# Double-buffering the PSUM output of the seven intra-group decay levels in the GLA head, with the vector engine's level steps reordered to match

A Trainium2 kernel in raw Bass, reviewed for correctness before it was run.

## The reference

~~~python
import jax, jax.numpy as jnp
from jax import lax
import numpy as np
D_MODEL = 1024
BATCH = 1
SEQ = 1024
DEPTH = 2
DEC_BATCH = 1
DEC_SEQ = 32
PAST_LEN = 512
CHUNK = 64
N_A = DEPTH // 2
N_B = DEPTH - N_A
GLA_HEADS = 4
GLA_DK = D_MODEL // 2 // GLA_HEADS
GLA_DV = D_MODEL // GLA_HEADS
GLA_GATE_RANK = 16
GLA_TAU = 16.0
MLA_HEADS = 8
NOPE_DIM = 128
ROPE_DIM = 64
V_DIM = 128
Q_RANK = 512
KV_RANK = 256
ROPE_THETA = 10000.0
Q_BLOCK = 128
D_FF = 2816
CONV_W = 3
EPS = 1e-6
kernel_name = "yoco_gla_mla_convglu_stream_step"
def rmsnorm(x, g):
    xf = x.astype(jnp.float32)
    y = xf * lax.rsqrt(jnp.mean(xf * xf, axis=-1, keepdims=True) + EPS)
    return (y * g.astype(jnp.float32)).astype(x.dtype)
def rope(x, pos):
    half = ROPE_DIM // 2
    inv = ROPE_THETA ** (-jnp.arange(half, dtype=jnp.float32) * 2.0 / ROPE_DIM)
    ang = pos.astype(jnp.float32)[:, None] * inv[None, :]
    shp = (ang.shape[0],) + (1,) * (x.ndim - 3) + (half,)
    cos, sin = jnp.cos(ang).reshape(shp), jnp.sin(ang).reshape(shp)
    xf = x.astype(jnp.float32)
    x1, x2 = xf[..., :half], xf[..., half:]
    return jnp.concatenate([x1 * cos - x2 * sin, x1 * sin + x2 * cos], axis=-1).astype(x.dtype)
def causal_dwconv(u, prev, w, b):
    L = u.shape[1]
    full = jnp.concatenate([prev.astype(u.dtype), u], axis=1)
    out = b + sum(full[:, i:i + L] * w[i] for i in range(CONV_W))
    return out, full[:, -(CONV_W - 1):]
def conv_glu(h, prev, w_in, conv_w, conv_b, w_out):
    g, u = jnp.split(h @ w_in, [D_FF], axis=-1)
    gc, new_prev = causal_dwconv(g, prev, conv_w, conv_b)
    return (jax.nn.gelu(gc, approximate=False) * u) @ w_out, new_prev
def gla_chunk_step(S, inp):
    q, k, v, log_a = inp
    L = q.shape[2]
    b = jnp.cumsum(log_a, axis=2)
    causal = jnp.tril(jnp.ones((L, L), dtype=bool))[:, :, None]
    diff = b[:, :, :, None, :] - b[:, :, None, :, :]
    decay = jnp.exp(jnp.where(causal, diff, -jnp.inf))
    scores = jnp.sum(q[:, :, :, None, :] * k[:, :, None, :, :] * decay, axis=-1)
    o = jnp.einsum('bhij,bhjv->bhiv', scores, v) + jnp.einsum('bhid,bhdv->bhiv', q * jnp.exp(b), S)
    b_last = b[:, :, -1:, :]
    S_new = jnp.exp(b_last[:, :, 0, :])[..., None] * S + jnp.einsum('bhjd,bhjv->bhdv', k * jnp.exp(b_last - b), v)
    return S_new, o
def gla_mixer(h, S0, w_in, w_a1, w_a2, b_a, out_norm, w_out):
    B, L, _ = h.shape
    dk, dv = GLA_HEADS * GLA_DK, GLA_HEADS * GLA_DV
    q, k, v, r = jnp.split(h @ w_in, [dk, 2 * dk, 2 * dk + dv], axis=-1)
    log_a = jax.nn.log_sigmoid(((h @ w_a1) @ w_a2 + b_a).astype(jnp.float32)) / GLA_TAU
    def heads(t, d):
        return t.reshape(B, L, GLA_HEADS, d).transpose(0, 2, 1, 3).astype(jnp.float32)
    c = min(CHUNK, L)
    n = L // c
    def chunks(t):
        return t.reshape(B, GLA_HEADS, n, c, t.shape[-1]).transpose(2, 0, 1, 3, 4)
    xs = (chunks(heads(q, GLA_DK) * GLA_DK ** -0.5), chunks(heads(k, GLA_DK)),
          chunks(heads(v, GLA_DV)), chunks(heads(log_a, GLA_DK)))
    S, o = lax.scan(gla_chunk_step, S0.astype(jnp.float32), xs)
    o = o.transpose(1, 0, 3, 2, 4).reshape(B, L, GLA_HEADS, GLA_DV)
    o = rmsnorm(o, out_norm).reshape(B, L, dv).astype(h.dtype) * jax.nn.silu(r)
    return o @ w_out, S.astype(S0.dtype)
def mla_shared_kv(s, pos, past_ckv, past_kpe, kv_stream_norm, w_mla_dkv, mla_kv_norm,
                  mla_kp_norm, w_mla_ukv, mla_kn_norm):
    h = rmsnorm(s, kv_stream_norm)
    ckv, kpe = jnp.split(h @ w_mla_dkv, [KV_RANK], axis=-1)
    ckv = rmsnorm(ckv, mla_kv_norm)
    kpe = rope(rmsnorm(kpe, mla_kp_norm), pos)
    if past_ckv is None:
        all_ckv, all_kpe, k_pos = ckv, kpe, pos
    else:
        all_ckv = jnp.concatenate([past_ckv.astype(ckv.dtype), ckv], axis=1)
        all_kpe = jnp.concatenate([past_kpe.astype(kpe.dtype), kpe], axis=1)
        k_pos = jnp.arange(past_ckv.shape[1] + s.shape[1], dtype=jnp.int32)
    B, T, _ = all_ckv.shape
    kv = (all_ckv @ w_mla_ukv).reshape(B, T, MLA_HEADS, NOPE_DIM + V_DIM)
    k_nope = rmsnorm(kv[..., :NOPE_DIM], mla_kn_norm)
    v = kv[..., NOPE_DIM:]
    return ckv, kpe, k_nope, all_kpe, v, k_pos
def mla_attend(q_nope, q_pe, q_pos, k_nope, k_pe, v, k_pos):
    B, Lq = q_nope.shape[:2]
    scale = (NOPE_DIM + ROPE_DIM) ** -0.5
    k_chunk = k_pos // CHUNK
    def block(args):
        qn, qp, qpos = args
        s = (jnp.einsum('bqhd,bkhd->bhqk', qn, k_nope, preferred_element_type=jnp.float32)
             + jnp.einsum('bqhd,bkd->bhqk', qp, k_pe, preferred_element_type=jnp.float32)) * scale
        mask = k_chunk[None, :] <= (qpos // CHUNK)[:, None]
        p = jax.nn.softmax(jnp.where(mask, s, -jnp.inf), axis=-1)
        return jnp.einsum('bhqk,bkhd->bqhd', p.astype(v.dtype), v)
    if Lq > Q_BLOCK and Lq % Q_BLOCK == 0:
        n = Lq // Q_BLOCK
        def qb(t):
            return t.reshape((B, n, Q_BLOCK) + t.shape[2:]).swapaxes(0, 1)
        o = lax.map(block, (qb(q_nope), qb(q_pe), q_pos.reshape(n, Q_BLOCK)))
        return o.swapaxes(0, 1).reshape(B, Lq, MLA_HEADS, V_DIM)
    return block((q_nope, q_pe, q_pos))
def mla_layer(h, pos, k_nope, k_pe, v, k_pos, w_dq, q_norm, w_uq, qn_norm, qp_norm, w_out):
    B, L, _ = h.shape
    cq = rmsnorm(h @ w_dq, q_norm)
    q = (cq @ w_uq).reshape(B, L, MLA_HEADS, NOPE_DIM + ROPE_DIM)
    q_nope = rmsnorm(q[..., :NOPE_DIM], qn_norm)
    q_pe = rope(rmsnorm(q[..., NOPE_DIM:], qp_norm), pos)
    o = mla_attend(q_nope, q_pe, pos, k_nope, k_pe, v, k_pos)
    return o.reshape(B, L, MLA_HEADS * V_DIM) @ w_out
def run_trunk(x, pos, gla_S0, ffn_prev0, past_ckv, past_kpe,
              norm_mix, norm_ffn, w_ffn_in, ffn_conv_w, ffn_conv_b, w_ffn_out,
              w_gla_in, w_gla_a1, w_gla_a2, b_gla_a, gla_out_norm, w_gla_out,
              w_mla_dq, mla_q_norm, w_mla_uq, mla_qn_norm, mla_qp_norm, w_mla_out,
              kv_stream_norm, w_mla_dkv, mla_kv_norm, w_mla_ukv, mla_kn_norm, mla_kp_norm):
    new_gla, new_ffn = [], []
    new_ckv = new_kpe = None
    shared = None
    for l in range(DEPTH):
        h = rmsnorm(x, norm_mix[l])
        if l < N_A:
            o, S = gla_mixer(h, gla_S0[l], w_gla_in[l], w_gla_a1[l], w_gla_a2[l], b_gla_a[l],
                             gla_out_norm[l], w_gla_out[l])
            new_gla.append(S)
        else:
            if shared is None:
                new_ckv, new_kpe, k_nope, k_pe_all, v_all, k_pos = mla_shared_kv(
                    x, pos, past_ckv, past_kpe, kv_stream_norm, w_mla_dkv, mla_kv_norm,
                    mla_kp_norm, w_mla_ukv, mla_kn_norm)
                shared = (k_nope, k_pe_all, v_all, k_pos)
            j = l - N_A
            o = mla_layer(h, pos, shared[0], shared[1], shared[2], shared[3], w_mla_dq[j],
                          mla_q_norm[j], w_mla_uq[j], mla_qn_norm[j], mla_qp_norm[j], w_mla_out[j])
        x = x + o
        h = rmsnorm(x, norm_ffn[l])
        o, prev = conv_glu(h, ffn_prev0[l], w_ffn_in[l], ffn_conv_w[l], ffn_conv_b[l], w_ffn_out[l])
        new_ffn.append(prev)
        x = x + o
    return x, jnp.stack(new_gla), jnp.stack(new_ffn), new_ckv, new_kpe
def setup_inputs(seed: int = 0) -> dict:
    key = jax.random.key(seed)
    ks = iter(jax.random.split(key, 40))
    def nrm(shape, scale=1.0):
        return scale * jax.random.normal(next(ks), shape, jnp.float32)
    def gain(shape):
        return 1.0 + nrm(shape, 0.02)
    dk, dv = GLA_HEADS * GLA_DK, GLA_HEADS * GLA_DV
    return {
        "x_prompt": nrm((BATCH, SEQ, D_MODEL)),
        "x_sample": nrm((DEC_BATCH, DEC_SEQ, D_MODEL)),
        "state_gla": nrm((N_A, DEC_BATCH, GLA_HEADS, GLA_DK, GLA_DV)),
        "state_ffn_conv": nrm((DEPTH, DEC_BATCH, CONV_W - 1, D_FF)),
        "cache_mla_ckv": nrm((DEC_BATCH, PAST_LEN, KV_RANK)),
        "cache_mla_kpe": nrm((DEC_BATCH, PAST_LEN, ROPE_DIM)),
        "norm_mix": gain((DEPTH, D_MODEL)),
        "norm_ffn": gain((DEPTH, D_MODEL)),
        "w_ffn_in": nrm((DEPTH, D_MODEL, 2 * D_FF), D_MODEL ** -0.5),
        "ffn_conv_w": nrm((DEPTH, CONV_W, D_FF), CONV_W ** -0.5),
        "ffn_conv_b": nrm((DEPTH, D_FF), 0.02),
        "w_ffn_out": nrm((DEPTH, D_FF, D_MODEL), 0.5 * D_FF ** -0.5),
        "w_gla_in": nrm((N_A, D_MODEL, 2 * dk + 2 * dv), D_MODEL ** -0.5),
        "w_gla_a1": nrm((N_A, D_MODEL, GLA_GATE_RANK), D_MODEL ** -0.5),
        "w_gla_a2": nrm((N_A, GLA_GATE_RANK, dk), GLA_GATE_RANK ** -0.5),
        "b_gla_a": nrm((N_A, dk), 0.1),
        "gla_out_norm": gain((N_A, GLA_DV)),
        "w_gla_out": nrm((N_A, dv, D_MODEL), 0.5 * dv ** -0.5),
        "w_mla_dq": nrm((N_B, D_MODEL, Q_RANK), D_MODEL ** -0.5),
        "mla_q_norm": gain((N_B, Q_RANK)),
        "w_mla_uq": nrm((N_B, Q_RANK, MLA_HEADS * (NOPE_DIM + ROPE_DIM)), Q_RANK ** -0.5),
        "mla_qn_norm": gain((N_B, NOPE_DIM)),
        "mla_qp_norm": gain((N_B, ROPE_DIM)),
        "w_mla_out": nrm((N_B, MLA_HEADS * V_DIM, D_MODEL), 0.5 * (MLA_HEADS * V_DIM) ** -0.5),
        "kv_stream_norm": gain((D_MODEL,)),
        "w_mla_dkv": nrm((D_MODEL, KV_RANK + ROPE_DIM), D_MODEL ** -0.5),
        "mla_kv_norm": gain((KV_RANK,)),
        "w_mla_ukv": nrm((KV_RANK, MLA_HEADS * (NOPE_DIM + V_DIM)), KV_RANK ** -0.5),
        "mla_kn_norm": gain((NOPE_DIM,)),
        "mla_kp_norm": gain((ROPE_DIM,)),
    }
def reference(x_prompt, x_sample, state_gla, state_ffn_conv, cache_mla_ckv, cache_mla_kpe,
              norm_mix, norm_ffn, w_ffn_in, ffn_conv_w, ffn_conv_b, w_ffn_out,
              w_gla_in, w_gla_a1, w_gla_a2, b_gla_a, gla_out_norm, w_gla_out,
              w_mla_dq, mla_q_norm, w_mla_uq, mla_qn_norm, mla_qp_norm, w_mla_out,
              kv_stream_norm, w_mla_dkv, mla_kv_norm, w_mla_ukv, mla_kn_norm, mla_kp_norm):
    weights = (norm_mix, norm_ffn, w_ffn_in, ffn_conv_w, ffn_conv_b, w_ffn_out,
               w_gla_in, w_gla_a1, w_gla_a2, b_gla_a, gla_out_norm, w_gla_out,
               w_mla_dq, mla_q_norm, w_mla_uq, mla_qn_norm, mla_qp_norm, w_mla_out,
               kv_stream_norm, w_mla_dkv, mla_kv_norm, w_mla_ukv, mla_kn_norm, mla_kp_norm)
    bp, lp = x_prompt.shape[0], x_prompt.shape[1]
    p_pos = jnp.arange(lp, dtype=jnp.int32)
    gla0 = jnp.zeros((N_A, bp, GLA_HEADS, GLA_DK, GLA_DV), x_prompt.dtype)
    ffn0 = jnp.zeros((DEPTH, bp, CONV_W - 1, D_FF), x_prompt.dtype)
    y_prompt, gla_p, ffn_p, ckv_p, kpe_p = run_trunk(x_prompt, p_pos, gla0, ffn0, None, None, *weights)
    past = cache_mla_ckv.shape[1]
    s_pos = past + jnp.arange(x_sample.shape[1], dtype=jnp.int32)
    y_sample, gla_s, ffn_s, ckv_s, kpe_s = run_trunk(x_sample, s_pos, state_gla, state_ffn_conv,
                                                     cache_mla_ckv, cache_mla_kpe, *weights)
    return (y_prompt, y_sample, gla_p, ffn_p, ckv_p, kpe_p, gla_s, ffn_s, ckv_s, kpe_s)
_drawn_inputs = setup_inputs
def setup_inputs(seed=0):
    import zlib
    import numpy as np
    out = dict(_drawn_inputs(seed))
    spreads = {}
    factors = {'cache_mla_kpe': 3.42,
     'ffn_conv_b': 6.778,
     'gla_out_norm': 8.0,
     'mla_q_norm': 8.0,
     'mla_qn_norm': 8.0,
     'mla_qp_norm': 30.233,
     'kv_stream_norm': 2.774,
     'mla_kv_norm': 3.056,
     'mla_kn_norm': 8.0,
     'mla_kp_norm': 9.134}
    for name, (base, spread) in spreads.items():
        noise = np.random.default_rng([zlib.crc32(name.encode()), seed]).standard_normal(out[name].shape)
        drawn = base * np.exp(spread * noise) if base else spread * noise
        out[name] = __import__('jax').numpy.asarray(drawn.astype(out[name].dtype))
    for name, factor in factors.items():
        out[name] = (out[name] * factor).astype(out[name].dtype)
    return out
~~~

## The kernel before

This version passed the check below.

Parts that the change does not touch are left out, as marked.

~~~python
from contextlib import ExitStack
import numpy as np
import concourse.bass as bass
from concourse import mybir
F32 = mybir.dt.float32
F32R = mybir.dt.float32r
U32 = mybir.dt.uint32
ALU = mybir.AluOpType
ACT = mybir.ActivationFunctionType
AX = mybir.AxisListType
P = 128
D = 1024
KD = D // P
SEQ, DEC, PAST = 1024, 32, 512
T = SEQ + DEC
TC = T // 3
NCH = T // TC
EPS = 1e-6
GH, DK, DV, GRANK = 4, 128, 256, 16
GRP = 128
NG = SEQ // GRP
LEVELS = (64, 32, 16, 8, 4, 2, 1)
TAU = 16.0
MH, NOPE, ROPE, QR, KVR = 8, 128, 64, 512, 256
NKEY = SEQ + PAST + DEC
KC = NKEY // 4
KT = 13
MP = MH // 2
SCALE = float(NOPE + ROPE) ** -0.5
MASKED = -1e30
FF = 2816
NF = FF // P
NFG = NF // 2
ND = 8
NT = ND
NG2 = 3
NLO = NG2
NU = NF - 1
TH = T // 2
HH = TH // 2
HK = KD // 2
QB = HK * P
WC = 2048
TOK = [(t * P, P) for t in range(NG)] + [(SEQ, DEC)]
R_MIX, R_FFN, R_KVS, R_GON, R_BA, R_QN, R_KVN, R_KN, R_QNN, R_QP, R_KP = \
# ... lines 46 to 48 left out
def constants():
# ... lines 50 to 65 left out
    table = np.concatenate([np.tile(np.cos(ang), (4, 1)), np.tile(np.sin(ang), (4, 1))], axis=1)
    return c, masks, table.astype(np.float32)
def build(nc, A, O):
    ctx = ExitStack()
    with ctx:
# ... lines 71 to 74 left out
        H = KD * T
# ... lines 76 to 78 left out
        W = H + 2 * KD * T
# ... lines 80 to 82 left out
        R = W + 4 * WC
        SM = R + 18272
# ... lines 85 to 89 left out
        epsc = at("epsc", [P, 1], SM + 7 * P + 448)
        ebl = at("ebl", [P, NG + 1], SM + 7 * P + 448 + 8)
        mx = at("mx", [P, 2], SM + 7 * P + 448 + 24)
        nb = at("nb", [P, 2], SM + 7 * P + 448 + 32)
# ... lines 94 to 99 left out
        SQ_AT = {1: (R + 10752, R + 10752 + 6 * TC), 2: (R, R + 6 * TC), 3: (R, R + 16008)}
# ... lines 101 to 126 left out
        ZK = 5 * GRANK
# ... lines 128 to 135 left out
        HB = HK * TH
        hflat = at("hflat", [P, 2 * KD * TH + KD * TH], R + HB)
        T_AT = {"T3": (R, R + HB), "T4": (R + 7 * HB, R + 2 * HB),
# ... lines 139 to 142 left out
        EXTRA = ("S2", "S3", "S4")
# ... lines 144 to 147 left out
        GA_AT = [T_AT[n] for n in ("T2", "T2", "T1")]
# ... lines 149 to 163 left out
        CP = KVR + ROPE
# ... lines 165 to 168 left out
        HL = H + 8 * T
# ... lines 170 to 184 left out
        KVW, UQW = 2 * 512, 4 * 384
        KV_AT, KVL_AT = (W, W + 2560), (W + 4096, W + 6656)
        UQ_AT, UQL_AT = (W + 1024, W - 2 * UQW), (W + 5120, W - UQW)
# ... lines 188 to 193 left out
        K_AT, KL_AT = (W + 2048 - NKEY, H), (W + 4096, H + NKEY)
        Q_AT = (R + 2 * NKEY + KT * P, H + 2 * NKEY)
        V_AT = (R + 2 * NKEY, H + 2 * NKEY + 2 * T)
        P_AT = (R + 2 * NKEY + KT * P + 2 * T, H + 2 * NKEY + 2 * T + KT * P)
# ... lines 198 to 208 left out
        AT = H + 2 * NKEY + 4 * T + KT * P
        aPT = [at(f"aPT{i}", [P, 8, P], AT + i * D) for i in range(2)]
        O_AT = (AT + 2 * D, M4)
        oh = [at(f"oh{i}", [P, 2, T], O_AT[i], F32R) for i in range(2)]
        ol = [at(f"ol{i}", [P, 2, T], O_AT[i] + 2 * T, F32R) for i in range(2)]
        MO_AT, MOL_AT = (R + 18272 - 176 - 2352, W + 2048), (W + 2048 - NKEY - 2 * D, R + 6 * NKEY)
# ... lines 215 to 219 left out
        ps = ctx.enter_context(nc.psum_tensor("ps", [P, 8, 512], F32))
        flat = ps[:, :, :].rearrange("p b n -> p (b n)")
        sems = {}
        SECOND = {"prod": ("z_mm", 12), "snap": ("z_ln", 24), "t_hi": ("b_exp", GH), "s_hi": ("o_root", NCH * GH),
# ... lines 224 to 230 left out
        def S(name):
            name = SECOND[name][0] if name in SECOND else name
            if name not in sems:
                sems[name] = ctx.enter_context(nc.semaphore(name))
# ... lines 235 to 280 left out
        A_BANKS, B_BANKS, C_BANKS = (0, 1, 2), (3, 4, 5), (6, 7)
        END_BANKS = (6, 3, 4, 5)
        SUM_BANKS = (2, 7, 6)
        def tc(j):
            return slice(j * TC, (j + 1) * TC)
        PIECES = [(0, 0, TC, 0), (1, 0, TC, TC), (2, 0, SEQ - 2 * TC, 2 * TC), (2, SEQ - 2 * TC, DEC, SEQ + 2)]
        POOL_LO = 4
        RING = 6
# ... lines 289 to 444 left out
        def tile_of(i, by_chunk):
            return (i % KD, i // KD) if by_chunk else (i // NCH, i % NCH)
        def down_pe(pe, c, before, a_hi, a_lo, bufs=None, ready=None, banks=C_BANKS,
                    after=None, by_chunk=True):
            slot, n, _, _ = c
# ... lines 450 to 464 left out
        def down_add(dve, before, i, j, m, banks):
            dve.wait_ge(S("down_mm"), before + i + 1)
            dve.tensor_tensor(xT[:, m, tc(j)], xT[:, m, tc(j)], ps[:, banks[i % len(banks)], 0:TC], ALU.add)\
               .then_inc(S("down_added"), 1)
        def down_dve(dve, before, banks=C_BANKS, by_chunk=True):
            for i in range(KD * NCH):
                m, j = tile_of(i, by_chunk)
# ... lines 472 to 485 left out
        QK = GH * DK
        U_SUM, U_DOWN, U_SIDE, U_EARLY = 6, 0, 4, 2
        def ORDER(f):
            return ("P1", "P2", "P3", "P6", "P5", "P7", "P4") if f == 1 else ("P1", "P2", "P6", "P5", "P7", "P4", "P3")
        FIRST_BANKS = (6, 7, 4, 5, 0, 1)
# ... lines 491 to 493 left out
        LATE_BANKS = (2, 3, 0, 1, 4, 5)
        PAIRS = ((3, 4), (0, 1), (2, 5), (6, 7))
        ROWS = [m for pair in PAIRS for m in pair]
        LOADS = [("X11", 0), ("group", 0), ("X21", 0), ("T1", 0), ("T3", 0), ("T4", 0), ("X22", 0), ("T2", 0),
                 ("X11", 1), ("X21", 1), ("T2", 1), ("T1", 1), ("T3", 1), ("X22", 1), ("T4", 1), ("group", 1), ("group", 2)]
        LOW_DVE = [("X11", 0), ("X21", 0), ("T1", 0), ("T3", 0), ("X22", 0), ("T2", 0), ("T4", 0),
                   ("X11", 1), ("X21", 1), ("T2", 1), ("T1", 1), ("T3", 1), ("X22", 1), ("T4", 1)]
        LOW_POOL = [("group", 0), ("group", 1), ("group", 2)]
        PER = {"prod": (7, 7), "summed": (4, 7), "s_sum": (4, 4), "s_hi": (2, 4), "s_lo": (3, 4), "snap": (3, 0)}
        T_HIS, T_LOS, T_SUMS = 4 + len(LOADS), 4 + len(LOW_DVE), 4 + 4 * NT
        A_LOADS = len(LOADS)
# ... lines 505 to 695 left out
        def pe_ffn_start(pe, c, n, m, b0):
            wv = w_views(c[0], 0, KD, 2 * P)
            pe.wait_ge(S("w_lo"), c[1] + 1)
            for j in range(NCH):
                for part, banks in enumerate((A_BANKS, B_BANKS)):
                    if part == 1 and j == 0:
                        pe.wait_ge(S("down_added"), 2 + 24 * b0)
# ... lines 703 to 832 left out
        def pe_down_first(pe, layer, c, before):
# ... lines 834 to 837 left out
            for i in range(KD * NCH):
# ... lines 839 to 846 left out
                last.then_inc(S("down_mm"), 1)
        def pe_down_ffn(pe, layer, c, before, g, after=None, banks=C_BANKS):
            wait_lo(pe, layer, "group", g)
            down_pe(pe, c, before, [fahi[g][:, k, :] for k in range(2)],
                    [falo[g][:, k, :] for k in range(2)], after=after, banks=banks)
        def pe_ffn(pe, layer, c0, b0, n, m):
# ... lines 853 to 860 left out
            pe_down_ffn(pe, layer, group_chunk(c0, 2), 24 * (b0 + 2), 2,
                        after=y_after(pe) if layer else sums_after(pe, 2), banks=C_BANKS if layer else END_BANKS)
        def act_ffn(act, layer, c0, m):
            st = par[:, 3, layer * 2 * NF:(layer + 1) * 2 * NF].rearrange("p (t f) -> p t f", t=2)
# ... lines 865 to 885 left out
            def up_first():
                act.wait_ge(S("up_mm"), layer + 1)
                act.wait_ge(S("a_stored0"), nth("a_stored0", 16 * NFG * layer))
                act.activation(hf32[:, TH:TH + TC], ps[:, B_BANKS[0], 0:TC], ACT.Copy)
                act.activation(middle(hf32, TH + TC, T - TC),
                               ps[:, B_BANKS[1], 0:TC].rearrange("p (a b) -> p a b", a=2), ACT.Copy)
                act.activation(hf32[:, 2 * T - TC:2 * T], ps[:, B_BANKS[2], 0:TC], ACT.Copy).then_inc(S("gate_taken"), 1)
            def snap(f, n):
                act.wait_ge(S("prod"), cnt("prod", layer, f, ORDER(f).index(("P1", "P6", "P7")[n]) + 1))
# ... lines 895 to 989 left out
        def dve_ffn(dve, layer, c0, b0, m):
# ... lines 991 to 1283 left out
            else:
                for i in range(KD * NCH):
                    m_, j = tile_of(i, True)
                    down_add(dve, 24 * (b0 + NG2 - 1), i, j, m_, C_BANKS)
                    if i in (14, 15):
                        dve.wait_ge(S("css_mm"), i - 13)
# ... lines 1290 to 1311 left out
                        last = pool.tensor_tensor(lo[:, k, cols], raw[:, k, cols], hi[:, k, cols].bitcast(F32), ALU.subtract)
                last.then_inc(S("a_lo"), 1)
            def a_low(g):
                wait_hi(pool, layer, "group", g)
                quarters(fahi[g], fa32[g], falo[g])
            def group_split(g):
                pool.wait_ge(S("w_lo"), group_chunk(c0, g)[1])
                pool_split(pool, group_chunk(c0, g), WC)
            norm_pool(pool, 1 + 2 * layer, m)
            pool.wait_ge(S("w_lo"), c0 + 3)
            for f in range(2, NF):
                if f > 2:
                    w_low_in(f)
                w_low_first(f)
                w_low_side(f)
                w_low_last(f)
            group_split(0)
            a_low(0)
            group_split(1)
            a_low(1)
            a_low(2)
            group_split(2)
        def blocks(v, hl_, n=T):
            return v[:, 0:n].rearrange("p (b t) -> p b t", t=2 * hl_)
        def level_cols(hl_):
            return T if 2 * hl_ <= DEC else SEQ
        def gc(h, i):
            return chunk(C_GLA + i, h, 2)
        GLA_DOWN = (6, 7, 3, 4, 5)
        GLA_END = (6, 3, 4, 5)
        def scan_cols(j):
            return slice((0, 256, 640)[j], (256, 640, T)[j])
        Z_BANKS = ((6, 7, 6, 7), (6, 7, 0, 3), (6, 7, 1, 4))
        def z_bank_free(who, j, h):
            u = GH * j + h
            if j and h >= 2:
                who.wait_ge(S("qk_sb"), 2 * j + h - 3)
            elif u >= 2:
                before = u - 2 if j < 2 else u - 4
                who.wait_ge(S("z_min"), before + 1)
        def pe_gla_t(pe, j):
            wv = views((a1hi, a1lo), 0, KD, GRANK)
            for k in range(KD):
                row_ready(pe, 0, j, k)
                last = mm3(ps[0:GRANK, B_BANKS[j], 0:TC], [v[:, k, :] for v in wv],
                           (hh[:, k, tc(j)], hl[:, k, tc(j)]), k == 0, k == KD - 1)
            last.then_inc(S("t_mm"), 1)
        def pe_gla_z(pe, j, heads):
            pe.wait_ge(S("t_sb"), 2 * (j + 1))
# ... lines 1361 to 1364 left out
        def pe_gla_qk(pe, c, i, j):
            wv = w_views(c[0], 0, KD, 2 * DK)
            for k in range(KD):
                last = mm3(ps[:, (A_BANKS, B_BANKS)[i][j], 0:TC], [v[:, k, i * DK:(i + 1) * DK] for v in wv],
                           (hh[:, k, tc(j)], hl[:, k, tc(j)]), k == 0, k == KD - 1)
            last.then_inc(S("qk_mm"), 1)
        def pe_gla_head(pe, h, banks, after=None):
            def v_unit(t):
                if t == 0:
                    pe.wait_ge(S("w_lo"), gc(h, 1)[1] + 1)
                    pe.wait_ge(S("qk_sb"), h * 6 + 5)
                    pe.wait_ge(S("z_min"), 2 * GH)
                if t >= 3:
                    pe.wait_ge(S("v_sb"), h * 9 + t - 2)
                t0, n = TOK[t]
                wv_ = w_views(gc(h, 1)[0], 0, KD, DV)
                out = ps[0:n, A_BANKS[t % 3], 0:DV]
                for k in range(KD):
                    xh_, xl_ = hh[:, k, t0:t0 + n], hl[:, k, t0:t0 + n]
                    nc.tensor.matmul(out, xh_, wv_[0][:, k, :], start=(k == 0), stop=False)
                    nc.tensor.matmul(out, xl_, wv_[0][:, k, :], start=False, stop=False)
                    last_ = nc.tensor.matmul(out, xh_, wv_[1][:, k, :], start=False, stop=(k == KD - 1))
                last_.then_inc(S("v_mm"), 1)
            def level(n_):
                hl_ = LEVELS[n_]
                pe.wait_ge(S("lvl_qk"), h * 7 + n_ + 1)
                pe.wait_ge(S("lvl_P"), h * 9 + n_ + 2)
                for g in range(NG):
                    rhs = gqd[:, g * GRP:(g + 1) * GRP].rearrange("p (b u t) -> p b u t", u=2, t=hl_)[:, :, 1, :]
                    out_ = ps[:, C_BANKS[0], g * 64:(g + 1) * 64].rearrange("p (b t) -> p b t", t=hl_)
                    last_ = pe.matmul(out_, gkd[:, g * GRP:(g + 1) * GRP], rhs, start=True, stop=True)
                if 2 * hl_ <= DEC:
                    rhs = gqd[:, SEQ:T].rearrange("p (b u t) -> p b u t", u=2, t=hl_)[:, :, 1, :]
                    out_ = ps[0:DEC, C_BANKS[1], 0:DEC // 2].rearrange("p (b t) -> p b t", t=hl_)
                    last_ = pe.matmul(out_, gkd[:, SEQ:T], rhs, start=True, stop=True)
                last_.then_inc(S("lvl_mm"), 1)
            v_unit(0)
            pe.wait_ge(S("qk_sb"), h * 6 + 6)
            pe.wait_ge(S("z_min"), NCH * GH)
            pe.wait_ge(S("down_added"), h * 24 + 2)
            for g in range(NG):
                cols = slice(g * GRP, (g + 1) * GRP)
                last = pe.matmul(ps[:, C_BANKS[g // 4], (g % 4) * P:(g % 4 + 1) * P],
                                 gq[:, 1, cols], gq[:, 0, cols], start=True, stop=True)
            last.then_inc(S("diag_mm"), 1)
            v_unit(1)
            pe.wait_ge(S("lvl_P"), h * 9 + 1)
            pe.matmul(ps[0:DEC, C_BANKS[0], 0:DEC], gq[:, 1, SEQ:T], gq[:, 0, SEQ:T],
                      start=True, stop=True).then_inc(S("diag_mm"), 1)
            for n_ in range(len(LEVELS)):
                level(n_)
                v_unit(2 + n_)
            def r_unit(i, j, between=None):
                wv_ = w_views(gc(h, 2)[0], 0, KD, DV)
                if (i, j) == (0, 0):
                    pe.wait_ge(S("w_lo"), gc(h, 2)[1] + 1)
                if i == 0:
                    pe.wait_ge(S("v_sb"), h * 9 + 7 + j)
# ... lines 1423 to 1433 left out
            pe.wait_ge(S("kdec"), h + 1)
            pe.wait_ge(S("lvl_P"), h * 9 + 9)
            for g, (t0, n) in enumerate(TOK):
                last = pe.transpose(ps[0:n, KT_BANKS[g // 4], (g % 4) * P:(g % 4 + 1) * P],
# ... lines 1438 to 1449 left out
            state_step(1)
            r_unit(0, 2, lambda k: state_step(k + 2) if k + 2 <= NG else None)
            pe.wait_ge(S("qb"), h + 1)
            for r_ in range(6):
# ... lines 1454 to 1457 left out
                for g in groups:
                    t0, n = TOK[g]
                    out = ps[:, C_BANKS[r_ % 2], (g % 4) * P:(g % 4) * P + n]
                    vc = slice(vt * P, (vt + 1) * P)
                    last = pe.matmul(out, gV[0:n, g, vc], gP[0:n, t0:t0 + n], start=True, stop=(g == 0))
                    if g > 0:
                        if r_ < 3:
                            pe.wait_ge(S("state"), h * 9 + g)
                        s0 = gS0[:, vc] if g == NG else gS[:, g - 1, vc]
                        last = pe.matmul(out, s0, gqd[:, t0:t0 + n], start=False, stop=True)
                last.then_inc(S("o_mm"), 1)
            r_unit(1, 0)
            for j in range(NCH):
                pe.wait_ge(S("o_pair"), h * NCH + j + 1)
                pe.matmul(ps[:, B_BANKS[j], 0:TC], ones[:, :], gq[:, 0, tc(j)], start=True, stop=True)\
                  .then_inc(S("o_sum_mm"), 1)
            r_unit(1, 1)
# ... lines 1475 to 1482 left out
        STATE_BANKS = (3, 4)
        KT_BANKS = (6, 7, 5)
# ... lines 1485 to 1519 left out
        def act_gla_qk(act, n, i, j):
            act.wait_ge(S("qk_mm"), n)
            act.activation(gq[:, i, tc(j)], ps[:, (A_BANKS, B_BANKS)[i][j], 0:TC], ACT.Copy,
                           scale=DK ** -0.5 if i == 0 else 1.0).then_inc(S("qk_sb"), 1)
        def act_gla_decays(act, h, n_):
# ... lines 1525 to 1530 left out
        def act_gla_start(act):
            def t_copy(j):
# ... lines 1533 to 1535 left out
                for r_ in (0, 4):
                    last = act.activation(zs[r_ * GRANK:(r_ + 1) * GRANK, tc(j)], ps[0:GRANK, B_BANKS[j], 0:TC], ACT.Copy)
                last.then_inc(S("t_sb"), 1)
            def z_abs(j, h):
# ... lines 1540 to 1580 left out
        def act_gla_head(act, h, final=False):
# ... lines 1582 to 1600 left out
            act.activation(gqd[:, :], bh, ACT.Exp, scale=1.0 / TAU).then_inc(S("b_exp"), 1)
            act.activation(ebl[:, 0:NG], bh[:, 0:SEQ].rearrange("p (g t) -> p g t", t=GRP)[:, :, GRP - 1],
                           ACT.Exp, scale=1.0 / TAU)
            act.activation(ebl[:, NG:NG + 1], bh[:, T - 1:T], ACT.Exp, scale=1.0 / TAU).then_inc(S("end_b"), 1)
            def silu(i, j):
                act.wait_ge(S("r_mm"), h * 6 + 3 * i + j + 1)
# ... lines 1607 to 1616 left out
            act.wait_ge(S("state"), h * 9 + 9)
            for out, g in ((O["gla_prompt"], NG - 1), (O["gla_sample"], NG)):
                act.dma_start(out[0, 0, bass.ds(h, 1)].rearrange("h d v -> d (h v)"), gS[:, g, :])\
                   .then_inc(S("state_out"), 16)
            for r_ in range(6):
                vt, part = r_ // 3, r_ % 3
                t0, n = ((0, 512), (512, 512), (SEQ, DEC))[part]
                act.wait_ge(S("o_mm"), h * 6 + r_ + 1)
                act.activation(go[:, vt, t0:t0 + n], ps[:, C_BANKS[r_ % 2], 0:n], ACT.Copy)\
                   .then_inc(S("o_sb"), 1)
                act.wait_ge(S("o_sb"), h * 6 + r_ + 1)
                act.activation(gq[:, vt, t0:t0 + n], go[:, vt, t0:t0 + n], ACT.Square).then_inc(S("o_sq"), 1)
            log_exp_table(act)
            for j in range(NCH):
                act.wait_ge(S("o_sum_mm"), h * NCH + j + 1)
                act.activation(gq[:, 0, tc(j)], ps[:, B_BANKS[j], 0:TC], ACT.Ln, bias=epsc[:, 0:1],
                               scale=1.0 / DV).then_inc(S("o_ln"), 1)
                act.wait_ge(S("o_ln"), h * NCH + j + 1)
# ... lines 1635 to 1668 left out
        def dve_gla_head(dve, h, final, between=None):
            bh = gb[:, bass.ds(h, 1), :].rearrange("p h t -> p (h t)")
            def lvl_e(n_):
                hl_ = LEVELS[n_]
                v, b = blocks(ge, hl_, level_cols(hl_)), blocks(bh, hl_, level_cols(hl_))
                dve.wait_ge(S("lvl_qk"), h * 7 + n_)
                dve.tensor_tensor(v, b, b[:, :, hl_ - 1:hl_].broadcast_to(list(v.shape)), ALU.subtract)\
                   .then_inc(S("lvl_e"), 1)
            def lvl_qk(n_):
                hl_ = LEVELS[n_]
                n = level_cols(hl_)
                dve.wait_ge(S("lvl_exp"), h * 7 + n_ + 1)
                if n_ == 0:
                    dve.wait_ge(S("qk_sb"), h * 6 + 6)
                    dve.wait_ge(S("kd_zero"), h + 1)
                else:
                    dve.wait_ge(S("lvl_mm"), h * 7 + n_)
                e = blocks(ge, hl_, n)
                dve.tensor_tensor(blocks(gqd, hl_, n)[:, :, hl_:2 * hl_], blocks(gq[:, 0, :], hl_, n)[:, :, hl_:2 * hl_],
                                  e[:, :, hl_:2 * hl_], ALU.mult)
                dve.tensor_tensor(blocks(gkd, hl_, n)[:, :, 0:hl_], blocks(gq[:, 1, :], hl_, n)[:, :, 0:hl_],
                                  e[:, :, 0:hl_], ALU.mult).then_inc(S("lvl_qk"), 1)
            def lvl_P(n_):
                hl_ = LEVELS[n_]
                dve.wait_ge(S("lvl_mm"), h * 7 + n_ + 1)
                apart(dve)
                m = masks[:, n_ * 64:(n_ + 1) * 64]
                if 2 * hl_ <= DEC:
                    dve.copy_predicated(
                        gP[0:DEC, SEQ:T].rearrange("p (b u t) -> p b u t", u=2, t=hl_)[:, :, 1, :],
                        m[0:DEC, 0:DEC // 2].rearrange("p (b t) -> p b t", t=hl_),
                        ps[0:DEC, C_BANKS[1], 0:DEC // 2].rearrange("p (b t) -> p b t", t=hl_))
                dve.copy_predicated(
                    gP[:, 0:SEQ].rearrange("p (b u t) -> p b u t", u=2, t=hl_)[:, :, 1, :]
                    .rearrange("p (g b) t -> p g b t", g=NG),
                    m.rearrange("p (o b t) -> p o b t", o=1, t=hl_).broadcast_to([P, NG, 64 // hl_, hl_]),
                    ps[:, C_BANKS[0], :].rearrange("p (g b t) -> p g b t", g=NG, t=hl_))\
                   .then_inc(S("lvl_P"), 1)
            lvl_qk(0)
            dve.wait_ge(S("diag_mm"), h * 2 + 1)
            for i in range(2):
                v = gP[:, 512 * i:512 * (i + 1)].rearrange("p (g t) -> p g t", t=P)
                last = dve.tensor_tensor(v, ps[:, C_BANKS[i], :].rearrange("p (g t) -> p g t", t=P),
                                         ident[:, :].rearrange("p (o t) -> p o t", o=1).broadcast_to([P, 4, P]),
                                         ALU.mult)
            last.then_inc(S("lvl_P"), 1)
            lvl_e(1)
            dve.wait_ge(S("diag_mm"), h * 2 + 2)
            dve.tensor_tensor(gP[0:DEC, SEQ:T], ps[0:DEC, C_BANKS[0], 0:DEC], ident[0:DEC, 0:DEC], ALU.mult)\
               .then_inc(S("lvl_P"), 1)
            dve.wait_ge(S("lvl_P"), h * 9 + 2)
            for n_ in range(len(LEVELS)):
                lvl_P(n_)
                if n_ + 1 < len(LEVELS):
                    lvl_qk(n_ + 1)
                if n_ + 2 < len(LEVELS):
                    lvl_e(n_ + 2)
                if between is not None:
                    between(n_)
            dve.wait_ge(S("lvl_qk"), h * 7 + 7)
            for v, b, n in ((ge[:, 0:SEQ], bh[:, 0:SEQ], GRP), (ge[:, SEQ:T], bh[:, SEQ:T], DEC)):
                v, b = v.rearrange("p (g t) -> p g t", t=n), b.rearrange("p (g t) -> p g t", t=n)
                last = dve.tensor_tensor(v, b[:, :, n - 1:n].broadcast_to(list(v.shape)), b, ALU.subtract)
            last.then_inc(S("end_e"), 1)
            dve.wait_ge(S("end_exp"), h + 1)
            dve.tensor_tensor(ge[:, :], ge[:, :], gq[:, 1, :], ALU.mult).then_inc(S("kdec"), 1)
            dve.wait_ge(S("b_exp"), h + 1)
            dve.tensor_tensor(gqd[:, :], gqd[:, :], gq[:, 0, :], ALU.mult).then_inc(S("qb"), 1)
            dve.wait_ge(S("end_b"), h + 1)
            dve.wait_ge(S("s0_loaded"), h * 16 + 16)
            dve.wait_ge(S("state_out"), h * 32 + 16)
            for g in range(NG + 1):
                dve.wait_ge(S("state_mm"), h * 9 + g + 1)
                src = ps[:, STATE_BANKS[g % 2], 0:DV]
                if g == 0:
                    dve.tensor_copy(gS[:, 0, :], src).then_inc(S("state"), 1)
                else:
                    dve.wait_ge(S("state"), h * 9 + g)
                    old = gS0[:, :] if g == NG else gS[:, g - 1, :]
                    dve.scalar_tensor_tensor(gS[:, g, :], old, ebl[:, g:g + 1], src, ALU.mult, ALU.add)\
                       .then_inc(S("state"), 1)
            for j in range(NCH):
# ... lines 1751 to 1772 left out
        def dve_gla(dve):
            def t_low(j):
                dve.wait_ge(S("t_sb"), 2 * j + 1)
                dve.tensor_tensor(zs[2 * GRANK:3 * GRANK, tc(j)], ps[0:GRANK, B_BANKS[j], 0:TC],
                                  zs[0:GRANK, tc(j)].bitcast(F32), ALU.subtract).then_inc(S("t_sb"), 1)
            def z_min(j, h):
# ... lines 1779 to 1843 left out
        def pool_gla(pool):
# ... lines 1845 to 1852 left out
            norm_out_pool(pool, 0, [0])
            pool.wait_ge(S("x_mm"), 2 * (NG + 1))
            pool.memset(zs[:, :].bitcast(F32), 0.0).then_inc(S("z_mask"), 1)
            x_pairs(2)
# ... lines 1857 to 1882 left out
        MLA_N = (KVR, P, 2 * P, 2 * P)
        MLA_ROW = (R_KVS, R_KVS, R_MIX + KD, R_MIX + KD)
# ... lines 1885 to 1903 left out
        MIDDLE_ORDER = ("k0.0 k0.1 late.0 v.0 k0.2 ks0.0 ks0.1 k0.3 p.0 ks0.2 p.1 ks0.3 ps.0 p.2 v.1 k1.0 ps.1 v.2 ps.2 "
                         "v.3 ks1.0 q0.0 q0.1 k1.1 qs0.0 k1.2 qs0.1 q0.2 ks1.1 ks1.2 r.0 k1.3 qs0.2 v.4 r.1 ks1.3 v.5 q1.0 "
                         "q1.1 q1.2 v.6 qs1.0 r.2 qs1.1 qs1.2")
        LAST_ORDER = ("k0.0 late.0 k0.1 k0.2 k0.3 ks0.0 v.0 ks0.1 p.0 ks0.2 p.1 ks0.3 p.2 ps.0 k1.0 v.1 ps.1 v.2 k1.1 "
# ... lines 1908 to 1929 left out
        PREP = prep_all()
        AT_UNIT = {u: i for i, u in enumerate(PREP)}
        HILO = [u for u in PREP if u[0] and u[1] in "kqp" and u[:3] != (MP - 1, "q", 1)]
        ON_DVE = [u[1] in "vr" for u in PREP]
        TAKEN = [("unit_dve", sum(ON_DVE[:i + 1])) if ON_DVE[i] else ("unit_act", i + 1 - sum(ON_DVE[:i + 1]))
                 for i in range(len(PREP))]
        LAST = {"k": 3, "ks": 3, "q": 2, "qs": 2, "p": 2, "ps": 2, "r": 2, "v": 6}
        TAIL = len(PREP) - 6
        TAIL_BANKS = (1, 5, 4, 6, 7, 1)
# ... lines 1939 to 1996 left out
        Q_USERS = [u[:3] for u in PREP if u[1] in "qp" and u[3] == 0]
# ... lines 1998 to 2003 left out
        NORMS = [u[:3] for u in PREP if u[1] in ("ks", "qs", "ps") and u[3] == LAST[u[1]]]
# ... lines 2005 to 2226 left out
        ATT = [(t * P, P, 0, P * (t + 1)) for t in range(NG)] + [(SEQ, DEC, SEQ, PAST + DEC)]
        UP = [0, 1, 2, 8, 3, 4, 5, 6, 7]
        FIRST = [0, 7, 6, 5, 4, 3, 8, 2, 1]
        STEPS = [(h, t) for h in range(MH) for t in (UP if h % 2 else UP[::-1] if h else FIRST)]
        NS = len(STEPS)
# ... lines 2232 to 2239 left out
        ROUNDS = [-(-len(key_tiles(t)) // 4) for _, t in STEPS]
        ROUND_END = [sum(ROUNDS[:s + 1]) for s in range(NS)]
# ... lines 2242 to 2247 left out
        FILL = [0, 0, 1, 1, 1, 2, 2, 2, 2, 2, 2, 2, 2, 2, 1, 1, 1, 0]
        LAST_FILL = 5
# ... lines 2250 to 2275 left out
        FILL_BANK = (7,)
        LAST_FILL_BANKS = (7, 0, 1)
        LAST_BANKS = (3, 4, 5, 6)
        def last_bank(i):
            return LAST_FILL_BANKS[i % 3] if i < LAST_FILL else LAST_BANKS[(i - LAST_FILL) % len(LAST_BANKS)]
        SPLITS = []
# ... lines 2282 to 2284 left out
        FIRST_LO = [("q", 0), ("p", 0)]
# ... lines 2286 to 2391 left out
        def act_att(act):
            for s in range(NS + 2):
# ... lines 2394 to 2403 left out
                if 1 <= s <= NS:
# ... lines 2405 to 2409 left out
                    for r_ in range(ROUNDS[s - 1]):
# ... lines 2411 to 2415 left out
                        buf, bank = aPT[(s - 1) % 2], 4 + g % 2
                        if t == NG and r_ == ROUNDS[s - 1] - 1:
                            nt -= 1
                            act.activation(buf[0:DEC, i0 + nt, 0:m], ps[0:DEC, bank, nt * P:nt * P + m], ACT.Copy)
# ... lines 2420 to 2455 left out
        def dve_att(dve):
# ... lines 2457 to 2461 left out
            for s in range(NS + 2):
                if s < NS:
# ... lines 2464 to 2467 left out
                    dve.wait_ge(S("scores"), s + 1)
                    if t < NG:
                        dve.memset(flat[0:64, c0 + nk - 64:c0 + nk], MASKED).then_inc(S("masked"), 1)
                        dve.wait_ge(S("masked"), sum(t_ < NG for _, t_ in STEPS[:s + 1]))
                    dve.tensor_reduce(mx[0:m, two], flat[0:m, c0:c0 + nk], AX.X, ALU.max).then_inc(S("max"), 1)
                    dve.wait_ge(S("max"), s + 1)
# ... lines 2474 to 2477 left out
                if s >= 2:
# ... lines 2479 to 2482 left out
                    dve.tensor_tensor(ol[o][:, h % 2, q0:q0 + m], ps[:, 6, 0:m],
                                      oh[o][:, h % 2, q0:q0 + m].bitcast(F32), ALU.subtract).then_inc(S("o_lo"), 1)
                early = s < NS and STEPS[s][1] == NG
                if early:
                    add(s, 1)
# ... lines 2488 to 2525 left out
        CQ_SUM_BANKS = (6, 7, 0)
        SWAPS = [(0, 512), (512, 512), (SEQ, DEC)]
        OUT_AT = {(2, 0): (0, 1), (2, 1): (2, 3), (2, 2): (4, 5), (3, 0): (6, 7), (3, 1): (8,)}
        def pe_mla(pe):
            pe.wait_ge(S("w_lo"), C_MLA + 1)
            wv = w_views(C_MLA % 2, 0, KD, KVR)
            for j in range(NCH):
                for i in range(2):
                    for k in range(KD):
                        if i == 0:
                            row_ready(pe, 2, j, k)
                        last = mm3(ps[:, (A_BANKS, B_BANKS)[i][j], 0:TC], [v[:, k, i * P:(i + 1) * P] for v in wv],
                                   (hh[:, k, tc(j)], hl[:, k, tc(j)]), k == 0, k == KD - 1)
                        if (j, i, k) == (0, 1, 3):
# ... lines 2540 to 2551 left out
            for j in range(NCH):
                for i in range(2):
                    last = pe.matmul(ps[:, B_BANKS[j], 0:TC], ones[:, :], cqr[:, i, tc(j)], start=(i == 0), stop=(i == 1))
            last.then_inc(S("ckv_mm"), 1)
            pe.wait_ge(S("cache_loaded"), 16 * 5)
            pe.wait_ge(S("down_added"), 2 + 24 * B_MLA)
            for r_ in range(3):
                if r_ == 2:
                    pe.wait_ge(S("kpe_sb"), 1)
                for t in range(4):
                    if r_ < 2:
                        last = pe.transpose(ps[:, C_BANKS[r_], t * P:(t + 1) * P],
                                            cst[:, t, r_ * P:(r_ + 1) * P], ident[:, :])
                    else:
# ... lines 2566 to 2574 left out
            def swap(part):
# ... lines 2576 to 2581 left out
                t0, n = SWAPS[part]
                pe.matmul(ps[:, C_BANKS[part % 2], 0:n], rot[:, :], kpe[:, t0:t0 + n], start=True, stop=True)\
                  .then_inc(S("kpe_mm"), 1)
            def out_turn(t):
# ... lines 2586 to 2589 left out
                if t >= 2:
                    pe.wait_ge(S("out_sb"), t - 1)
                bank = C_BANKS[(t + 1) % 2]
                for i_ in range(2):
                    pe.transpose(ps[0:n, bank, i_ * P:(i_ + 1) * P], cqr[:, 2 + i_, t0:t0 + n], ident[:, :])
                pe.transpose(ps[0:n, bank, KVR:CP], kpe[0:ROPE, t0:t0 + n], ident[0:ROPE, 0:ROPE]).then_inc(S("out_mm"), 1)
            for i in range(4):
# ... lines 2597 to 2606 left out
                for j in range(NCH):
                    for k in range(KD):
                        last = mm3(ps[:, (B_BANKS, A_BANKS)[i % 2][j], 0:TC],
                                   [v[:, k, (i % 2) * P:(i % 2 + 1) * P] for v in wv],
                                   (hh[:, k, tc(j)], hl[:, k, tc(j)]), k == 0, k == KD - 1)
# ... lines 2612 to 2637 left out
        def act_mla(act):
            split_scaled_act(act, 1)
            for i in range(2):
                act.wait_ge(S("ckv_mm"), i + 1)
                for j in range(NCH):
                    bank = (A_BANKS, B_BANKS)[i][j]
                    act.activation(cqr[:, 2 + i, tc(j)], ps[:, bank, 0:TC], ACT.Copy)
                    last = act.activation(cqr[:, i, tc(j)], ps[:, bank, 0:TC], ACT.Square)
# ... lines 2646 to 2653 left out
            for j in range(NCH):
                last = act.activation(cqr[:, 0, tc(j)], ps[:, B_BANKS[j], 0:TC], ACT.Ln, bias=epsc[:, 0:1],
                                      scale=1.0 / KVR)
            last.then_inc(S("ckv_root"), 1)
            for r_ in range(2):
                act.wait_ge(S("cache_mm"), r_ + 1)
                act.activation(chi[:, r_, SEQ:SEQ + PAST], ps[:, C_BANKS[r_], 0:PAST], ACT.Copy)\
                   .then_inc(S("latent_hi"), 1)
            act.wait_ge(S("cache_mm"), 3)
# ... lines 2663 to 2682 left out
            def cq_copy(i):
# ... lines 2684 to 2687 left out
                for j in range(NCH):
                    last = act.activation(cqr[:, i, tc(j)], ps[:, (B_BANKS, A_BANKS)[i % 2][j], 0:TC], ACT.Copy)
                last.then_inc(S("cq_sb"), 1)
            cq_copy(0)
# ... lines 2692 to 2698 left out
            for t, (t0, n) in enumerate(TOK):
                act.wait_ge(S("out_mm"), t + 1)
                act.activation(ost[t // 3][0:n, t % 3, :], ps[0:n, C_BANKS[(t + 1) % 2], 0:CP], ACT.Copy)\
                   .then_inc(S("out_sb"), 1)
            cq_copy(2)
# ... lines 2704 to 2748 left out
        def dve_mla(dve):
            for i in (1, 2):
                scale_dve(dve, i)
            for r_ in range(3):
                dve.wait_ge(S("latent_hi"), r_ + 1)
                cached = slice(SEQ, SEQ + PAST)
                src, hi, lo = (ps[:, C_BANKS[r_], 0:PAST], chi[:, r_, cached], clo[:, r_, cached]) if r_ < 2 else \
                    (ps[ROPE:P, A_BANKS[0], 0:PAST], kph[ROPE:P, cached], khl[ROPE:P, cached])
                dve.tensor_tensor(lo, src, hi.bitcast(F32), ALU.subtract).then_inc(S("latent_lo"), 1)
# ... lines 2758 to 2766 left out
            for part, (t0, n) in enumerate(SWAPS):
                dve.wait_ge(S("kpe_mm"), part + 3)
                dve.tensor_tensor(kq[:, t0:t0 + n], ps[:, C_BANKS[part % 2], 0:n],
                                  cos[:, 1, t0:t0 + n], ALU.mult).then_inc(S("kpe_done"), 1)
            dve.tensor_tensor(kpe[:, :], kpe[:, :], cos[:, 0, :], ALU.mult).then_inc(S("kpe_done"), 1)
# ... lines 2772 to 2877 left out
        def x_last():
            t0, n = TOK[NG]
            return xT[:, :, t0:t0 + n], ps[:, 2, 0:KD * n].rearrange("p (k t) -> p k t", t=n)
        def x_tile(t, half):
# ... lines 2882 to 2884 left out
        Y_TILES = [(t, half) for t in range(5) for half in range(2)] + [(t, half) for half in range(2) for t in range(5, 9)]
        Y_READY = [8] * 4 + [16] * 6 + [20] * 4 + [24] * 4
        Y_AT = {9: (0,), 10: (1,), 11: (2,), 12: (3,), 17: (4,), 18: (5,), 19: (6,), 20: (7,), 21: (8, 9),
                22: (10, 11), 23: (12, 13)}
        Y_UNITS = []
# ... lines 2890 to 2917 left out
        def _(sp):
            def x_load(tiles):
                for t in tiles:
                    t0, n = TOK[t]
                    src = A["x_prompt"][0, t0:t0 + n, :] if t < NG else A["x_sample"][0]
                    sp.dma_start(xs[0:n, t, :], src).then_inc(S(f"x_loaded{t // 3}"), 16)
            x_load(range(3))
# ... lines 2925 to 2967 left out
            def y_left(units):
                for t, half, name, count in units:
                    t0, n = TOK[t]
                    cols = slice(half * 512, (half + 1) * 512)
                    sp.wait_ge(S(name), count)
                    dst = O["y_prompt"][0, t0:t0 + n, cols] if t < NG else O["y_sample"][0, :, cols]
                    sp.dma_start(dst, ys[0:n, t, cols]).then_inc(S("y_left"), 16)
            y_left(Y_UNITS[0:4])
# ... lines 2976 to 3022 left out
        def _(dve):
# ... lines 3024 to 3037 left out
            x_copies(range(6, NG))
            dve.wait_ge(S("x_mm"), 2 * (NG + 1))
            dve.tensor_copy(*x_last()).then_inc(S("x_turned"), 2)
            dve_gla(dve)
# ... lines 3042 to 3080 left out
INPUTS = ["x_prompt", "x_sample", "state_gla", "state_ffn_conv", "cache_mla_ckv", "cache_mla_kpe",
# ... lines 3082 to 3085 left out
OUTPUTS = [("y_prompt", (1, SEQ, D)), ("y_sample", (1, DEC, D)), ("gla_prompt", (1, 1, GH, DK, DV)),
# ... lines 3087 to 3089 left out
SCRATCH = [("s_t", (NT, P, 4, TH)), ("s_x", (P, KD, T)), ("s_a", (NF, P, T)), ("s_k", (MH, P, NKEY)), ("s_q", (MH, P, T)), ("s_p", (MP, P, T)), ("s_v", (MH, P, KT * P))]
def kernel(**inputs):
# ... lines 3092 to 3098 left out
    for name, a in arrays.items():
        A[name] = nc.dram_tensor(name, a.shape, mybir.dt.from_np(a.dtype), kind="ExternalInput").ap()
    for name, shape in OUTPUTS:
        O[name] = nc.dram_tensor("out_" + name, shape, F32, kind="ExternalOutput").ap()
    for name, shape in SCRATCH:
        A[name] = nc.dram_tensor(name, shape, F32, kind="Internal").ap()
# ... lines 3105 to 3108 left out
~~~

## The change

The change alternates the prompt scores between banks 7 and 6 and the decode scores between banks 3 and 4 through `level_banks`, and loosens the tensor engine's `lvl_P` wait by one. The vector engine now prepares the next level's `gqd`/`gkd` and the following `ge` before it merges the current level, so preparation and merging overlap with matmuls.

~~~diff
--- before.py
+++ after.py
@@ -1332,8 +1332,10 @@
             a_low(2)
             group_split(2)
         def blocks(v, hl_, n=T):
             return v[:, 0:n].rearrange("p (b t) -> p b t", t=2 * hl_)
+        def level_banks(n_):
+            return C_BANKS[(n_ + 1) % 2], B_BANKS[n_ % 2]
         def level_cols(hl_):
             return T if 2 * hl_ <= DEC else SEQ
         def gc(h, i):
             return chunk(C_GLA + i, h, 2)
@@ -1387,16 +1389,16 @@
                 last_.then_inc(S("v_mm"), 1)
             def level(n_):
                 hl_ = LEVELS[n_]
                 pe.wait_ge(S("lvl_qk"), h * 7 + n_ + 1)
-                pe.wait_ge(S("lvl_P"), h * 9 + n_ + 2)
+                pe.wait_ge(S("lvl_P"), h * 9 + n_ + 1)
                 for g in range(NG):
                     rhs = gqd[:, g * GRP:(g + 1) * GRP].rearrange("p (b u t) -> p b u t", u=2, t=hl_)[:, :, 1, :]
-                    out_ = ps[:, C_BANKS[0], g * 64:(g + 1) * 64].rearrange("p (b t) -> p b t", t=hl_)
+                    out_ = ps[:, level_banks(n_)[0], g * 64:(g + 1) * 64].rearrange("p (b t) -> p b t", t=hl_)
                     last_ = pe.matmul(out_, gkd[:, g * GRP:(g + 1) * GRP], rhs, start=True, stop=True)
                 if 2 * hl_ <= DEC:
                     rhs = gqd[:, SEQ:T].rearrange("p (b u t) -> p b u t", u=2, t=hl_)[:, :, 1, :]
-                    out_ = ps[0:DEC, C_BANKS[1], 0:DEC // 2].rearrange("p (b t) -> p b t", t=hl_)
+                    out_ = ps[0:DEC, level_banks(n_)[1], 0:DEC // 2].rearrange("p (b t) -> p b t", t=hl_)
                     last_ = pe.matmul(out_, gkd[:, SEQ:T], rhs, start=True, stop=True)
                 last_.then_inc(S("lvl_mm"), 1)
             v_unit(0)
             pe.wait_ge(S("qk_sb"), h * 6 + 6)
@@ -1689,21 +1691,22 @@
                 dve.tensor_tensor(blocks(gkd, hl_, n)[:, :, 0:hl_], blocks(gq[:, 1, :], hl_, n)[:, :, 0:hl_],
                                   e[:, :, 0:hl_], ALU.mult).then_inc(S("lvl_qk"), 1)
             def lvl_P(n_):
                 hl_ = LEVELS[n_]
+                dve.wait_ge(S("lvl_P"), h * 9 + n_ + 2)
                 dve.wait_ge(S("lvl_mm"), h * 7 + n_ + 1)
                 apart(dve)
                 m = masks[:, n_ * 64:(n_ + 1) * 64]
                 if 2 * hl_ <= DEC:
                     dve.copy_predicated(
                         gP[0:DEC, SEQ:T].rearrange("p (b u t) -> p b u t", u=2, t=hl_)[:, :, 1, :],
                         m[0:DEC, 0:DEC // 2].rearrange("p (b t) -> p b t", t=hl_),
-                        ps[0:DEC, C_BANKS[1], 0:DEC // 2].rearrange("p (b t) -> p b t", t=hl_))
+                        ps[0:DEC, level_banks(n_)[1], 0:DEC // 2].rearrange("p (b t) -> p b t", t=hl_))
                 dve.copy_predicated(
                     gP[:, 0:SEQ].rearrange("p (b u t) -> p b u t", u=2, t=hl_)[:, :, 1, :]
                     .rearrange("p (g b) t -> p g b t", g=NG),
                     m.rearrange("p (o b t) -> p o b t", o=1, t=hl_).broadcast_to([P, NG, 64 // hl_, hl_]),
-                    ps[:, C_BANKS[0], :].rearrange("p (g b t) -> p g b t", g=NG, t=hl_))\
+                    ps[:, level_banks(n_)[0], :].rearrange("p (g b t) -> p g b t", g=NG, t=hl_))\
                    .then_inc(S("lvl_P"), 1)
             lvl_qk(0)
             dve.wait_ge(S("diag_mm"), h * 2 + 1)
             for i in range(2):
@@ -1715,15 +1718,14 @@
             lvl_e(1)
             dve.wait_ge(S("diag_mm"), h * 2 + 2)
             dve.tensor_tensor(gP[0:DEC, SEQ:T], ps[0:DEC, C_BANKS[0], 0:DEC], ident[0:DEC, 0:DEC], ALU.mult)\
                .then_inc(S("lvl_P"), 1)
-            dve.wait_ge(S("lvl_P"), h * 9 + 2)
             for n_ in range(len(LEVELS)):
-                lvl_P(n_)
                 if n_ + 1 < len(LEVELS):
                     lvl_qk(n_ + 1)
                 if n_ + 2 < len(LEVELS):
                     lvl_e(n_ + 2)
+                lvl_P(n_)
                 if between is not None:
                     between(n_)
             dve.wait_ge(S("lvl_qk"), h * 7 + 7)
             for v, b, n in ((ge[:, 0:SEQ], bh[:, 0:SEQ], GRP), (ge[:, SEQ:T], bh[:, SEQ:T], DEC)):
~~~

## The check

The check is the build for the chip, then a run in the instruction-level simulator with its race detector on. The run must end, and the outputs must be finite and agree with the reference within bounds. The ways it can end:

A. it passes
B. a data race: two accesses to the same memory (SBUF, PSUM or DRAM) that nothing orders, a PSUM bank conflict among them
C. a semaphore race: a wait that different increments can meet, or an increment or clear that is not ordered with a wait and can change what the wait sees
D. deadlock or hang: instructions wait on each other for ever, whether the build finds the cycle, the simulator stops, or the run times out
E. NaN or inf turns up in an output or on the way
F. wrong values: finite, but they differ from the reference by more than the check allows
G. a read of memory that was never written or still holds another tile's data, or an access out of bounds
H. the build refuses the kernel: no space, an operand or instruction that the hardware rules do not allow, or a check of the builder such as low-precision accumulation
I. the chip stops the program with an error

## The review, before the run

**Prompt banks.** `level_banks(n_)` gives `C_BANKS[(n_ + 1) % 2]`, which is 7 for even levels and 6 for odd ones. Per head, `lvl_P` counts 1 for the prompt diagonal, 2 for the decode diagonal and n+3 for level n. PE level n now waits for `h * 9 + n_ + 1`.
- Level 0 waits for 1. The prompt diagonal has then been read out of banks 6 and 7, so bank 7 is free. The decode diagonal may still be read, but it sits in bank 6.
- Level 1 waits for 2. The decode diagonal has been read, so bank 6 is free.
- Level n≥2 waits for n+1, which is the merge of level n−2, the last reader of the same bank. Level n−1, possibly still being merged, is in the other bank.

**Decode banks.** `2 * hl_ <= DEC` holds for n = 2..6, so banks 3, 4, 3, 4, 3 are used. Reuse is two levels apart and covered by the same wait. The decode `copy_predicated` is issued before the incrementing one on the same in-order engine, as before.

**Earlier users of banks 3 and 4.** This is the new exposure.
- The k projections use `B_BANKS`. PE waits for `qk_sb` at `h * 6 + 6`, all six copies, before the diagonal.
- The gate units z(1,3) and z(2,3) use banks 3 and 4. PE waits for `z_min` at `NCH * GH` = 12, and `z_bank_free` already treats `z_min` as a z bank's release.
- `GLA_DOWN` of the previous head includes 3, 4 and 5. PE waits for `down_added` at `h * 24 + 2`, the same 2 + 24·blocks form used elsewhere to mean every earlier block.
- `o_sum_mm` and the state steps of the previous head precede that down projection.

**Users during and after the levels.** `v_unit` writes `A_BANKS` only. `r_unit(0, j)` waits for `v_sb` at 7+j, which matches `A_BANKS[j]`. The transposes in `KT_BANKS` (6, 7, 5) wait for `lvl_P` at `h * 9 + 9`, and the state steps in banks 3 and 4 follow them. All level reads are finished by then.

**SBUF.** `lvl_qk(n+1)` overwrites `gqd`/`gkd` only after `lvl_mm` reaches `h * 7 + n + 1`, so level n has finished reading. `lvl_P` reads neither buffer, so moving it later is harmless. `lvl_e(n+2)` still waits for `lvl_qk` n+2 before it overwrites `ge`. `gP` merges are ordered by the new self-wait `h * 9 + n_ + 2`, exactly the count after the previous merge. At n=0 it covers both diagonals and replaces the removed wait.

**Deadlock.** At trip n the vector engine needs `lvl_mm` for level n. That level needs `lvl_qk` n+1, done one trip earlier, and `lvl_P` n+1, which is merge n−2. Neither depends on merge n. Merge n now follows `lvl_qk(n+1)`, which needs `lvl_exp` n+2. The scalar engine could hold that exponential behind a v copy only up to v unit n+1. That unit comes before level n, which does not need merge n. `between(n_)` still runs after the same three steps.

**Semaphores.** `lvl_P` still gets 9 increments per head and `lvl_mm` 7, each from one engine, with monotone waits. No alias offset changes.

**Shapes and accumulation.** Eight 64-column slices fill the 512 columns read. Decode writes and reads 16 columns on 32 partitions. Every level matmul is `start=True, stop=True`. The Trainium skill's PSUM page says a starting matmul clears status bits over the bank and the quadrants written. No group is left open in 3, 4, 6 or 7, since `v_unit` accumulates elsewhere. Values are unchanged.

**Least trust.** The claim that banks 3 and 4 are idle at level 2 rests partly on elided code: the gate readers, the down projection and `apart`. The visible waits dominate each of these.

A 91%, B 4%, C 1%, D 2%, E 0.5%, F 1%, G 0.2%, H 0.2%, I 0.1%

Forecast: A

## The result

The version passed the check. It also gave the right result on a Trainium2 chip.

## Which parts matter

Each of these was run through the same check:

- the change without its part at lines 1391 to 1394 (from `pe.wait_ge(S("lvl_P"), h * 9 + n_ + 2)`) of the kernel before: gave wrong values ("output 0 (1, 1024, 1024): relative error 1.129e+00 (under 2e-2 is asked for); farthest at (0, 52, 537): 8.54089641571045 for -10.84421157836914 / output 1 (1, 32, 1024): relative error 4.197e-05 (under 2e-2 is asked for); farthest at (0, 21, 970): -7.449466705322266 for -7.451101779937744 / output 2 (1, 1, 4, 128, 256): relative error 2.466e-06 (under 2e-2 is asked for); farthest at (0, 0, 1, 60, 225): -8.809459686279297 for -8.809540748596191")
- the change without its part at lines 1398 to 1693 (from `out_ = ps[0:DEC, C_BANKS[1], 0:DEC // 2].rearrange("p (b t) -> p b t",`) of the kernel before: failed with a data race ("PsumBankConflict: PSUM bank conflict (core 0): PE WRITE(ps) and the earlier DVE READ(ps) both use PSUM bank 7, partitions 0-31, and nothing orders them: the earlier instruction is DVE instruction #121 and engine PE is only synchronized with DVE instructions through #117. Two engines may not access one 2048-byte PSUM bank within the same 32-partition quadrant at the same time, reads included and whether or not their bytes overlap (here partitions 0-127 on DVE and 0-31 on PE): the bank is one single-ported RAM per partition and the hardware does not arbitr")
- the change without its part at lines 1719 to 1726 (from `dve.wait_ge(S("lvl_P"), h * 9 + 2)`) of the kernel before: passed the check

## Why

**The counts.** Per head, `lvl_P` reaches 1 when the prompt diagonal is merged, 2 when the decode diagonal is, and n+3 when level n is. The tensor engine now waits for `h * 9 + n_ + 1` before level n, which is the merge of level n−2. Merge n−1 may still be running, so level n may use no bank that merge n−1 reads.

**Prompt banks.** `C_BANKS[(n_ + 1) % 2]` gives 7, 6, 7, 6, 7, 6, 7.
- Level 0 waits for 1. The prompt diagonal has left banks 6 and 7, and the decode diagonal still to be read is in bank 6.
- Level 1 waits for 2, so bank 6 is free.
- From level 2 on, the last reader of the bank is merge n−2, exactly what the wait covers.

Writer and reader must take the bank from the same helper. The run that kept the old wait and `C_BANKS[0]` in the prompt `out_` shows why. The vector engine then read bank 7 on even levels, which still held the diagonal products of groups 4 to 7. Nothing raced, because that read is ordered after `diag_mm`. Output 0 was wrong by 1.129e+00, while output 1 passed with 4.197e-05, since the decode scores still matched. Output 2 passed too, as the state does not use `gP`.

**Decode banks.** Levels 2 to 6 have decode scores. They had to leave bank 7, which now holds prompt scores on even levels. Suppose they stay in `C_BANKS[1]`. Level 3 waits for `h * 9 + 4`, which covers merge 1. Merge 2 makes the count 5 and reads prompt scores from bank 7, so nothing orders it before level 3's decode write to bank 7. The second run failed that way: "PE WRITE(ps) and the earlier DVE READ(ps) both use PSUM bank 7". Its DVE side spans partitions 0-127, so it is not a decode read. The prompt diagonal also reads bank 7 on all partitions, but the waits before level 2 cover it, which leaves a prompt merge. In the new version level 3 writes banks 6 and 4, while merge 2 reads 7 and 3.

**Earlier users of banks 3 and 4.** The waits on `qk_sb` at `h * 6 + 6`, `z_min` at `NCH * GH` and `down_added` at `h * 24 + 2` stand before the diagonal matmuls. After the levels, the wait on `lvl_P` at `h * 9 + 9` precedes the transposes into banks 6 and 7, and the state steps shown come later still.

**Order of the merges into `gP`.** Before the change, level n waited for merge n−1, and merge n waited for level n, so merges were ordered through the tensor engine. The looser wait together with the new order of the steps ends that chain. `dve.wait_ge(S("lvl_P"), h * 9 + n_ + 2)` inside `lvl_P` restores it, asking exactly for the previous merge.

**Order of the steps.** At trip n, `lvl_qk(n_ + 1)` stands before merge n and waits for the matmuls of level n. Those need `lvl_qk(n)` and merge n−2, both earlier in the vector engine's code, so no cycle arises there. Keeping the old order and the old wait passed as well. The reordering is therefore not needed for correct results, and the old wait is merely redundant beside the new one.

**What is not settled.** No run removes the new self-wait alone. The second run lacked it too, but its report is about bank 7 and says nothing of `gP`. So whether the check needs that wait is not shown. Any gain in time was not run.

## On a chip

The version gave the right result on a Trainium2 chip, so the usual gap between a simulator pass and hardware is closed for that run. In general, the Trainium skill's PSUM page says the hardware does not arbitrate bank collisions and that colliding reads mostly return wrong data, so an overlap that depends on timing rests on the waits being right, as counted above. Nothing shown tests other timings on the chip.

## The review in hindsight

The forecast of A was right. The deciding step was the count that ties the loosened wait to a bank: "Level n≥2 waits for n+1, which is the merge of level n−2, the last reader of the same bank. Level n−1, possibly still being merged, is in the other bank." The decode half, "Reuse is two levels apart and covered by the same wait", applied the same count to banks 3 and 4. The run that left the decode scores in bank 7 fits that count, since level 3's wait does not cover merge 2, which reads bank 7. The run in which writer and reader disagreed about the prompt bank kept the old wait, so it does not test the count.

The deadlock paragraph also held, placing `lvl_qk(n+1)` before merge n and showing that level n does not need merge n. The run with the old order passing agrees that either order works.

The place given least trust, banks 3 and 4 being idle at level 2, raised no fault. That doubt was fair, since part of the code behind it is elided.

## What to carry to other kernels

When a wait is loosened by one step to allow double-buffering, count which reader it still covers, and check that every buffer written behind that wait alternates, not only the main one. Here the small decode scores had to leave bank 7 too, and leaving them there gave a bank conflict although their columns are few. Check that writer and reader compute the buffer from the same expression: a mismatch can read old but finite data with no race reported, as the first run did. Look also for orderings that the tighter wait gave indirectly, such as the order of successive merges on one engine.
